# Layer planner: post-processing of dense projections delayed by a configurable lag, and the first two query projections interleaved

A Trainium2 kernel in raw Bass, reviewed for correctness before it was run.

## The reference

~~~python
import jax, jax.numpy as jnp
from jax import lax
import numpy as np
D_MODEL = 1024
BATCH = 1
SEQ = 512
DEPTH = 2
HEAD_DIM = 64
N_HEADS_SB = 4
N_HEADS_FOX = 4
DIL_PATTERNS = ((128, 1), (512, 4), (2048, 16))
N_HEADS_PER_DIL = 4
N_HEADS_DIL = N_HEADS_PER_DIL * len(DIL_PATTERNS)
N_HEADS_MEM = 4
N_MEM = 256
N_BRANCH = 4
Q_BLOCK = 128
ROPE_THETA = 10000.0
EPS = 1e-6
NEG_BIG = -1e4
W_SB = N_HEADS_SB * HEAD_DIM
W_FOX = N_HEADS_FOX * HEAD_DIM
W_DILQKV = N_HEADS_DIL * HEAD_DIM
W_DIL = N_HEADS_PER_DIL * HEAD_DIM
W_MEM = N_HEADS_MEM * HEAD_DIM
IN_SPLITS = (W_SB,) * 4 + (W_FOX,) * 4 + (N_HEADS_FOX,) + (W_DILQKV,) * 3 + (W_DIL, W_MEM, W_MEM, N_BRANCH * D_MODEL)
D_IN = 4 * W_SB + 4 * W_FOX + N_HEADS_FOX + 3 * W_DILQKV + W_DIL + 2 * W_MEM + N_BRANCH * D_MODEL
kernel_name = 'hybrid_sb_fox_dilated_mem_gated'
F32 = jnp.float32
def rms_norm(x, g):
    x32 = x.astype(F32)
    y = x32 * lax.rsqrt(jnp.mean(x32 * x32, axis=-1, keepdims=True) + EPS)
    return (y * g.astype(F32)).astype(x.dtype)
def heads(t, n):
    return t.reshape(t.shape[:-1] + (n, HEAD_DIM))
def rope(x):
    S = x.shape[1]
    half = HEAD_DIM // 2
    inv = ROPE_THETA ** (-jnp.arange(half, dtype=F32) / half)
    ang = jnp.arange(S, dtype=F32)[:, None] * inv[None, :]
    cos = jnp.cos(ang)[None, :, None, :]
    sin = jnp.sin(ang)[None, :, None, :]
    x32 = x.astype(F32)
    x1, x2 = x32[..., :half], x32[..., half:]
    return jnp.concatenate([x1 * cos - x2 * sin, x2 * cos + x1 * sin], axis=-1).astype(x.dtype)
def stick_breaking_attention(q, k, v):
    B, S, H, _ = q.shape
    q = q * HEAD_DIM ** -0.5
    nb = S // Q_BLOCK
    outs = []
    for i in range(nb):
        n = i + 1
        qb = q[:, i * Q_BLOCK:(i + 1) * Q_BLOCK]
        kb, vb = k[:, :n * Q_BLOCK], v[:, :n * Q_BLOCK]
        z = jnp.einsum('bqhd,bkhd->bhqk', qb, kb, preferred_element_type=F32)
        qpos = i * Q_BLOCK + jnp.arange(Q_BLOCK)
        valid = jnp.arange(n * Q_BLOCK)[None, :] < qpos[:, None]
        z = jnp.where(valid, z, NEG_BIG).reshape(B, H, Q_BLOCK, n, Q_BLOCK)
        log_keep = jax.nn.log_sigmoid(-z)
        r_local = lax.cumsum(log_keep, axis=4, reverse=True)
        totals = r_local[..., 0]
        r_later = lax.cumsum(totals, axis=3, reverse=True) - totals
        a = jnp.exp(z + r_local + r_later[..., None]).reshape(B, H, Q_BLOCK, n * Q_BLOCK)
        outs.append(jnp.einsum('bhqk,bkhd->bqhd', a.astype(v.dtype), vb))
    return jnp.concatenate(outs, axis=1)
def forgetting_attention(q, k, v, log_f):
    B, S, H, _ = q.shape
    q = q * HEAD_DIM ** -0.5
    nb = S // Q_BLOCK
    Fk = jnp.transpose(lax.cumsum(log_f, axis=1), (0, 2, 1))[:, :, None, :]
    outs = []
    for i in range(nb):
        n = i + 1
        qb = q[:, i * Q_BLOCK:(i + 1) * Q_BLOCK]
        kb, vb = k[:, :n * Q_BLOCK], v[:, :n * Q_BLOCK]
        s = jnp.einsum('bqhd,bkhd->bhqk', qb, kb, preferred_element_type=F32) - Fk[..., :n * Q_BLOCK]
        qpos = i * Q_BLOCK + jnp.arange(Q_BLOCK)
        valid = jnp.arange(n * Q_BLOCK)[None, :] <= qpos[:, None]
        p = jax.nn.softmax(jnp.where(valid, s, -jnp.inf), axis=-1)
        outs.append(jnp.einsum('bhqk,bkhd->bqhd', p.astype(v.dtype), vb))
    return jnp.concatenate(outs, axis=1)
def dilated_window_attention(q, k, v, window, dilation):
    B, S, H, _ = q.shape
    scale = HEAD_DIM ** -0.5
    n_back = window // dilation
    L = S // dilation
    nb = -(-L // Q_BLOCK)
    Lp = nb * Q_BLOCK
    Bd = B * dilation
    def strided(t):
        t = t.reshape(B, L, dilation, H, HEAD_DIM).transpose(0, 2, 1, 3, 4)
        return t.reshape(Bd, L, H, HEAD_DIM)
    def band(t):
        t = jnp.pad(strided(t), ((0, 0), (Q_BLOCK, Lp - L), (0, 0), (0, 0)))
        t = t.reshape(Bd, nb + 1, Q_BLOCK, H, HEAD_DIM)
        return jnp.concatenate([t[:, :-1], t[:, 1:]], axis=2)
    qs = jnp.pad(strided(q), ((0, 0), (0, Lp - L), (0, 0), (0, 0))).reshape(Bd, nb, Q_BLOCK, H, HEAD_DIM)
    kb, vb = band(k), band(v)
    s = jnp.einsum('bnqhd,bnkhd->bnhqk', qs, kb, preferred_element_type=F32) * scale
    i = jnp.arange(Q_BLOCK)[:, None]
    c = jnp.arange(2 * Q_BLOCK)[None, :]
    dist = i + Q_BLOCK - c
    u_key = (jnp.arange(nb) * Q_BLOCK - Q_BLOCK)[:, None, None] + c[None]
    valid = (dist >= 0) & (dist <= n_back) & (u_key >= 0)
    s = jnp.where(valid[None, :, None], s, -jnp.inf)
    m = jnp.max(s, axis=-1, keepdims=True)
    p = jnp.exp(s - m)
    denom = jnp.sum(p, axis=-1, keepdims=True)
    o = jnp.einsum('bnhqk,bnkhd->bnqhd', (p / denom).astype(v.dtype), vb)
    lse = (m + jnp.log(denom))[..., 0]
    def unstrided(t):
        t = t[:, :L].reshape((B, dilation, L) + t.shape[2:])
        return jnp.swapaxes(t, 1, 2).reshape((B, S) + t.shape[3:])
    o = unstrided(o.reshape(Bd, Lp, H, HEAD_DIM))
    lse = unstrided(jnp.swapaxes(lse, 2, 3).reshape(Bd, Lp, H))
    return o, lse
def dilated_mixture(q, k, v):
    outs, lses = [], []
    for g, (window, dilation) in enumerate(DIL_PATTERNS):
        sl = slice(g * N_HEADS_PER_DIL, (g + 1) * N_HEADS_PER_DIL)
        o, lse = dilated_window_attention(q[:, :, sl], k[:, :, sl], v[:, :, sl], window, dilation)
        outs.append(o)
        lses.append(lse)
    w = jax.nn.softmax(jnp.stack(lses), axis=0)
    o = jnp.sum(w[..., None] * jnp.stack(outs).astype(F32), axis=0)
    return o.astype(q.dtype)
def memory_cross_attention(q, km, vm):
    s = jnp.einsum('bqhd,bmhd->bhqm', q, km, preferred_element_type=F32) * HEAD_DIM ** -0.5
    p = jax.nn.softmax(s, axis=-1)
    return jnp.einsum('bhqm,bmhd->bqhd', p.astype(vm.dtype), vm)
def hybrid_layer(x, mem, ln_g, mem_ln_g, qk_g, w_in, b_forget, w_mem_kv,
                 w_br_sb, w_br_fox, w_br_dil, w_br_mem, w_out):
    B, S, _ = x.shape
    h = rms_norm(x, ln_g)
    u = jnp.einsum('bsd,de->bse', h, w_in)
    split_idx = np.cumsum(IN_SPLITS)[:-1].tolist()
    (q_sb, k_sb, v_sb, z_sb, q_fx, k_fx, v_fx, z_fx, f_fx,
     q_dl, k_dl, v_dl, z_dl, q_mm, z_mm, gate_logits) = jnp.split(u, split_idx, axis=-1)
    o_sb = stick_breaking_attention(heads(q_sb, N_HEADS_SB), heads(k_sb, N_HEADS_SB),
                                    heads(v_sb, N_HEADS_SB)).reshape(B, S, W_SB)
    log_f = jax.nn.log_sigmoid((f_fx + b_forget).astype(F32))
    o_fx = forgetting_attention(rms_norm(heads(q_fx, N_HEADS_FOX), qk_g[0]),
                                rms_norm(heads(k_fx, N_HEADS_FOX), qk_g[1]),
                                heads(v_fx, N_HEADS_FOX), log_f).reshape(B, S, W_FOX)
    o_dl = dilated_mixture(rope(rms_norm(heads(q_dl, N_HEADS_DIL), qk_g[2])),
                           rope(rms_norm(heads(k_dl, N_HEADS_DIL), qk_g[3])),
                           heads(v_dl, N_HEADS_DIL)).reshape(B, S, W_DIL)
    mkv = jnp.einsum('bmd,de->bme', rms_norm(mem, mem_ln_g), w_mem_kv)
    km, vm = jnp.split(mkv, 2, axis=-1)
    o_mm = memory_cross_attention(rms_norm(heads(q_mm, N_HEADS_MEM), qk_g[4]),
                                  rms_norm(heads(km, N_HEADS_MEM), qk_g[5]),
                                  heads(vm, N_HEADS_MEM)).reshape(B, S, W_MEM)
    y_sb = jnp.einsum('bsc,cd->bsd', o_sb * jax.nn.silu(z_sb), w_br_sb)
    y_fx = jnp.einsum('bsc,cd->bsd', o_fx * jax.nn.silu(z_fx), w_br_fox)
    y_dl = jnp.einsum('bsc,cd->bsd', o_dl * jax.nn.silu(z_dl), w_br_dil)
    y_mm = jnp.einsum('bsc,cd->bsd', o_mm * jax.nn.silu(z_mm), w_br_mem)
    g = jax.nn.sigmoid(gate_logits.astype(F32)).astype(x.dtype).reshape(B, S, N_BRANCH, D_MODEL)
    merged = g[:, :, 0] * y_sb + g[:, :, 1] * y_fx + g[:, :, 2] * y_dl + g[:, :, 3] * y_mm
    return x + jnp.einsum('bsd,de->bse', merged, w_out)
def setup_inputs(seed: int = 0) -> dict:
    key = jax.random.key(seed)
    ks = jax.random.split(key, 13)
    def nrm(k, shape, fan_in):
        return jax.random.normal(k, shape, F32) * fan_in ** -0.5
    return {
        'x': jax.random.normal(ks[0], (BATCH, SEQ, D_MODEL), F32),
        'mem': jax.random.normal(ks[1], (BATCH, N_MEM, D_MODEL), F32),
        'ln_gain': 1.0 + 0.02 * jax.random.normal(ks[2], (DEPTH, D_MODEL), F32),
        'mem_ln_gain': 1.0 + 0.02 * jax.random.normal(ks[3], (DEPTH, D_MODEL), F32),
        'qk_gain': 1.0 + 0.02 * jax.random.normal(ks[4], (DEPTH, 6, HEAD_DIM), F32),
        'w_in': nrm(ks[5], (DEPTH, D_MODEL, D_IN), D_MODEL),
        'b_forget': jax.random.uniform(ks[6], (DEPTH, N_HEADS_FOX), F32, 2.0, 6.0),
        'w_mem_kv': nrm(ks[7], (DEPTH, D_MODEL, 2 * W_MEM), D_MODEL),
        'w_br_sb': nrm(ks[8], (DEPTH, W_SB, D_MODEL), W_SB),
        'w_br_fox': nrm(ks[9], (DEPTH, W_FOX, D_MODEL), W_FOX),
        'w_br_dil': nrm(ks[10], (DEPTH, W_DIL, D_MODEL), W_DIL),
        'w_br_mem': nrm(ks[11], (DEPTH, W_MEM, D_MODEL), W_MEM),
        'w_out': nrm(ks[12], (DEPTH, D_MODEL, D_MODEL), D_MODEL),
    }
def reference(x, mem, ln_gain, mem_ln_gain, qk_gain, w_in, b_forget, w_mem_kv,
              w_br_sb, w_br_fox, w_br_dil, w_br_mem, w_out):
    for l in range(DEPTH):
        x = hybrid_layer(x, mem, ln_gain[l], mem_ln_gain[l], qk_gain[l], w_in[l], b_forget[l],
                         w_mem_kv[l], w_br_sb[l], w_br_fox[l], w_br_dil[l], w_br_mem[l], w_out[l])
    return x
_drawn_inputs = setup_inputs
def setup_inputs(seed=0):
    import zlib
    import numpy as np
    out = dict(_drawn_inputs(seed))
    spreads = {}
    factors = {'ln_gain': 5.208, 'mem_ln_gain': 8.0, 'qk_gain': 8.0}
    for name, (base, spread) in spreads.items():
        noise = np.random.default_rng([zlib.crc32(name.encode()), seed]).standard_normal(out[name].shape)
        drawn = base * np.exp(spread * noise) if base else spread * noise
        out[name] = __import__('jax').numpy.asarray(drawn.astype(out[name].dtype))
    for name, factor in factors.items():
        out[name] = (out[name] * factor).astype(out[name].dtype)
    return out
~~~

## The kernel before

This version passed the check below.

Parts that the change does not touch are left out, as marked.

~~~python
from contextlib import ExitStack
import concourse.bass as bass
import numpy as np
from concourse import mybir
P = 128
D = 1024
S = 512
MEM = 256
DEPTH = 2
KT = D // P
HALF = KT // 2
TT = S // P
HD = 64
NH = 4
NG = 3
STRIDE = 4
ROPE_THETA = 10000.0
EPS = 1e-6
NEG = -1e30
EXP_CAP = 1e19
RAW_SLOTS = 4
SPLIT_SLOTS = 4
P_SLOTS = 3
ROOM = 5
F32 = mybir.dt.float32
F32R = mybir.dt.float32r
ALU = mybir.AluOpType
ACT = mybir.ActivationFunctionType
AX = mybir.AxisListType
DIL, SB, MM, FOX = "dil", "sb", "mem", "fox"
BRANCHES = (DIL, SB, MM, FOX)
W = NH * HD
COLS = {
# ... lines 34 to 39 left out
D_IN = GATE0 + 4 * D
GATE_ORDER = {SB: 0, FOX: 1, DIL: 2, MM: 3}
GAIN = {(FOX, "q"): 0, (FOX, "k"): 1, (DIL, "q"): 2, (DIL, "k"): 3, (MM, "q"): 4, (MM, "k"): 5}
N_ATT = {DIL: (4, 4), MM: (2, 2), FOX: (3, 4)}
class Tile:
    def __init__(self, kind, branch, idx):
        self.kind, self.branch, self.idx = kind, branch, idx
        self.items = []
        self.n = 0
        self.width = MEM if kind in ("mk", "mv") else S
# ... lines 50 to 52 left out
    @property
    def rope(self):
        return self.kind in "qk" and self.branch == DIL
    @property
    def raw(self):
        return self.kind not in ("g", "y", "o")
def plan_layer():
    steps, tiles, stream = [], [], []
    def add(kind, *args):
        steps.append((kind, *args))
    def source(t):
        if t.kind in ("mk", "mv"):
            return [("kv", h, (t.idx + 2 * (t.kind == "mv")) * P) for h in range(2)]
# ... lines 66 to 70 left out
            return [("out", h, t.idx * P) for h in range(2)]
        return [("in", h, COLS[t.branch][t.kind] + t.idx * P) for h in range(2)]
    def source_tiles(item):
        return 2 if stream[item][0] in BRANCHES else HALF
    def new(kind, branch=None, idx=0):
        t = Tile(kind, branch, idx)
        t.n = len(tiles)
        for s in source(t):
            t.items.append(len(stream))
            stream.append(s)
        tiles.append(t)
        return t
    def scores(b):
        if b == SB:
            order = [(p, j, e) for p in range(2) for j in reversed(range(TT)) for e in range(2)]
            for s in range(len(order) + 4):
                for kind, lag in (("sb_z", 0), ("sb_sum", 3), ("sb_pv", 4), ("sb_plus", 1), ("sb_soft", 0)):
                    if 0 <= s - lag < len(order):
                        yield (kind, *order[s - lag])
                if s >= 4 and order[s - 4][1:] == (0, 1):
                    yield ("pair", b, order[s - 4][0])
            return
        rows, cols = N_ATT[b]
        for h in range(NH):
            for c in range(rows):
                yield ("row", b, h, c)
        yield from [("room",)] * ROOM
        yield ("max", b)
        yield from [("room",)] * ROOM
        order = [(h, c) for h in range(NH) for c in range(cols)]
        later = []
        for s in range(len(order) + 2):
            if s < len(order):
                yield ("col", b, *order[s])
            if later:
                yield later.pop(0)
            if s >= 2:
                yield ("pv", b, *order[s - 2])
                h, c = order[s - 2]
                if c == cols - 1:
                    yield ("fin", b, h)
                    later += [("inv", b, h), ("fin2", b, h)]
                    if h % 2:
                        later.append(("pair", b, h // 2))
        yield from later
    last = [None, None]
    def dense(group, others=()):
        others = list(others)
        places = sum(source_tiles(n) for t in group for n in t.items)
        done = given = 0
        for t in group:
            for h, item in enumerate(t.items):
                add("split", item + SPLIT_SLOTS - 1)
                for i in range(source_tiles(item)):
                    add("mm", t, h, i)
                    done += 1
                    while given * places < len(others) * done:
                        steps.append(others[given])
                        given += 1
                if h == 0 and last[0]:
                    add("post2", last[0])
                    if last[1] and last[1].rope:
                        add("post4", last[1])
                if h == len(t.items) - 1:
                    add("post1", t)
                    if last[0]:
                        add("post3", last[0])
                    last[:] = t, last[0]
    def pair_of(kind, b):
        return [new(kind, b, i) for i in range(2)]
    for kt in range(KT):
        add("h", kt)
        if kt % 2 and kt // 2 < SPLIT_SLOTS - 1:
            add("split", kt // 2)
    add("h_end")
    dense([new("q", DIL, 0)])
    dense([new("q", DIL, i) for i in range(1, 6)], [("mem_square",), ("mem_scale",)] + [("mem_t", c) for c in range(4)])
    dense([new("k", DIL, i) for i in range(6)] + [new("v", DIL, i) for i in range(6)] + pair_of("z", DIL))
    dense(pair_of("mk", MM) + pair_of("mv", MM))
    dense(pair_of("z", SB) + pair_of("q", SB) + pair_of("k", SB) + pair_of("v", SB)
          + pair_of("z", MM) + [new("f", FOX)] + pair_of("q", MM) + pair_of("k", FOX), [*scores(DIL), *scores(SB)] + [("room",)] * 6)
    dense(pair_of("q", FOX) + pair_of("v", FOX) + pair_of("z", FOX) + [new("g", DIL, dt) for dt in range(KT)],
          [*scores(MM), *scores(FOX)])
    for dt in range(KT):
        dense([new("g", SB, dt)] + ([new("y", FOX, dt - 1)] if dt else []))
        dense([new("g", MM, dt), new("y", DIL, dt), new("y", SB, dt)])
        dense([new("g", FOX, dt), new("y", MM, dt)])
    dense([new("y", FOX, KT - 1)])
    dense([new("o", None, dt) for dt in range(KT)])
    add("x_sum")
    add("post2", last[0])
    add("post3", last[0])
    steps = [s for s in steps if s[0] != "split" or s[1] < len(stream)]
    return steps, tiles, stream
class Signal:
    def __init__(self, sem, keys):
        self.sem = sem
        self.n = {k: i + 1 for i, k in enumerate(keys)}
        assert len(self.n) == len(keys)
    def of(self, key):
        return self.sem, self.n[key]
class Ring:
    def __init__(self, n, users):
        self.n, self.users = n, users
        self.at = {u[0]: i for i, u in enumerate(users)}
    def slot(self, user):
        return self.at[user] % self.n
    def before(self, user):
        i = self.at[user] - self.n
        return self.users[i][1].of(self.users[i][2]) if i >= 0 else None
def constants():
    i = np.arange(P)
    k, q = i[:, None], i[None, :]
    pack = [
        k == q,
        k // HD == q // HD,
        np.ones((P, P)),
        k >= q,
        k < q,
        NEG * (k > q), NEG * (k >= q), NEG * (k < q), NEG * ((k > q) | ((q - k) % STRIDE != 0)),
    ]
    square = np.stack([np.broadcast_to(a, (P, P)).astype(np.float32) for a in pack], 1)
    pick = np.zeros((NH, NH, P), np.float32)
    pick[np.arange(NH), np.arange(NH)] = 1.0
    inv = np.float32(ROPE_THETA) ** (-np.arange(HD // 2, dtype=np.float32) / np.float32(HD // 2))
    ang = inv.astype(np.float32)[:, None] * np.arange(S, dtype=np.float32)[None]
    cos, sin = np.cos(ang), np.sin(ang)
    rope = np.stack([np.concatenate([cos, cos] * 2), np.concatenate([-sin, sin] * 2)], 1)
    return dict(square=square, pick=pick, rope=rope.astype(np.float32))
IDENT, HEADSUM, ONES, LATER, EARLIER, M_CAUSAL, M_STRICT, M_BAND, M_COMB = range(9)
def build(nc, x_in, mem_in_dram, ln_gain, mem_ln_gain, qk_gain, w_in, b_forget, w_mem_kv, w_br, w_out,
          c_square, c_pick, c_rope, out):
    steps, tiles, stream = plan_layer()
    n_items = len(stream)
    of_kind = lambda kind: [s[1:] for s in steps if s[0] == kind]
    x_dram = nc.dram_tensor("x_scratch", (P, KT * S), F32, kind="Internal").ap()
    ctx = ExitStack()
    with ctx:
        def sb(name, shape, dt=F32):
            return ctx.enter_context(nc.sbuf_tensor(name, shape, dt))
        def bank(name):
            return ctx.enter_context(nc.psum_tensor(name, [P, 512], F32))
        def sem(name):
            return ctx.enter_context(nc.semaphore(name))
        h_hi = sb("h_hi", [P, KT, S], F32R)
        h_lo = sb("h_lo", [P, KT, S], F32R)
        w_raw = sb("w_raw", [P, RAW_SLOTS, HALF * P])
        w_hi = sb("w_hi", [P, SPLIT_SLOTS, HALF * P], F32R)
        w_lo = sb("w_lo", [P, SPLIT_SLOTS, HALF * P], F32R)
        dq_hi, dq_lo, dk_hi, dk_lo = (sb(n, [P, 6, S], F32R) for n in ("dq_hi", "dq_lo", "dk_hi", "dk_lo"))
        sq_hi, sq_lo, sk_hi, sk_lo = (sb(n, [P, 2, S], F32R) for n in ("sq_hi", "sq_lo", "sk_hi", "sk_lo"))
# ... lines 222 to 234 left out
        o_norm = sb("o_norm", [P, S])
        rope = sb("rope", [P, 2, S])
        headsum = sb("headsum", [P, P])
        ones = sb("ones", [P, P])
# ... lines 239 to 283 left out
        T = bank("turn")
        R = [bank("score0"), bank("score1")]
# ... lines 286 to 302 left out
        def lsem(name):
            layer_sems.append(sem(name))
            return layer_sems[-1]
        def signal(name, keys):
            return Signal(lsem(name), list(keys))
        def posts(i, test):
            return [s[1].n for s in steps if s[0] == f"post{i}" and test(s[1])]
        def last_y(t):
            return (t.kind, t.branch, t.idx) == ("y", FOX, KT - 1)
# ... lines 312 to 316 left out
        v_tiles = [t.n for t in tiles if t.kind in ("v", "mv")]
        gates = [s[1].n for s in steps if (s[0] == "post1" and s[1].kind == "g")
                 or (s[0] == "post2" and s[1].kind == "z")]
        layer_done = lsem("layer_done")
        ln_placed = lsem("ln_placed")
# ... lines 322 to 355 left out
        rope_done = signal("rope_done", rope_tiles)
        qk_hi_ready = signal("qk_hi_ready", [s[1].n for s in steps if (s[0] == "post1" and plain(s[1]))
                                             or (s[0] in ("post3", "post4") and s[1].normed and s[1].rope == (s[0] == "post4"))])
        qk_lo_ready = signal("qk_lo_ready", [s[1].n for s in steps if (s[0] == "post2" and plain(s[1]))
                                             or (s[0] in ("post3", "post4") and s[1].normed and s[1].rope == (s[0] == "post4"))])
        v_turned = signal("v_turned", v_tiles)
        v_ready = signal("v_ready", v_tiles)
# ... lines 363 to 404 left out
        sb_pv_done = signal("sb_pv_done", sbk)
        assert layer_sems[-1].num - layer_sems[0].num + 1 == len(layer_sems)
        def bank_taken(t):
            if t.raw:
# ... lines 409 to 425 left out
        normed_users, turned_users = [], []
        for s in steps:
            if s[0] == "post2" and s[1].normed:
                normed_users.append((s[1].n, rope_done if s[1].branch == DIL else qk_lo_ready, s[1].n))
                if s[1].branch == DIL:
                    turned_users.append((s[1].n, qk_lo_ready, s[1].n))
            elif s[0] == "post2" and s[1].kind == "f":
                normed_users.append((s[1].n, f_sum, "scan"))
                turned_users.append((s[1].n, f_turned, 0))
            elif s == ("max", DIL):
                turned_users.append(("max", max_ready, DIL))
            elif s[0] == "fin" and s[1] == DIL:
                normed_users.append((s, o_ready, s[1:]))
                turned_users.append((s, o_kept, (s[2], 1)))
        normed_ring, turned_ring = Ring(1, normed_users), Ring(1, turned_users)
        gated_ring = Ring(2, [(n, y_added, n) for n in y_added.n] + [(tile_at["y", FOX, KT - 1], last_m, "sum")])
        turn_users, score_users, probs_users = [], [], []
        out_users = [[], [], []]
        for s in steps:
            if s[0] == "x_sum":
                turn_users.append(("x_sum", x_rstd, "ln"))
            elif s[0] == "post2" and s[1].normed:
                turn_users.append((s[1].n, rstd_ln, s[1].n))
            elif s[0] == "post2" and s[1].n in v_turned.n:
                turn_users.append((s[1].n, v_ready, s[1].n))
            elif s[0] == "post3" and s[1].kind == "f":
                turn_users.append((s[1].n, f_col_ready, 0))
            elif s == ("max", DIL):
                turn_users += [(("max", DIL, 0), max_kept, DIL), (("max", DIL, 1), max_ready, DIL)]
            elif s[0] == "max":
                turn_users.append((("max", s[1], 0), max_ready, s[1]))
            elif s[0] == "mem_t":
                score_users.append((s, mem_full, s[1]))
            elif s[0] == "row":
                score_users.append((s, row_max, s[1:]))
            elif s[0] == "col":
                score_users.append((s, p_ready, s[1:]))
                probs_users.append((s[1:], pv_done, s[1:]))
            elif s[0] == "sb_z":
                score_users.append((s, z_kept, s[1:]))
            elif s[0] == "sb_sum":
                probs_users.append((s[1:], sb_pv_done, s[1:]))
                if s[2] == TT - 1:
                    out_users[1 + s[3]].append(((SB, s[1]), log_a, (s[1], 0, s[3])))
            if s[0] == "sb_pv" and s[2:] == (TT - 1, 0):
                out_users[0].append(((SB, s[1]), pair_gated, (SB, s[1])))
            if s[0] == "pv" and s[3] == 0:
                b, h = s[1], s[2]
                if b == DIL:
                    out_users[h % 2].append(((b, h), o_kept, (h, 1)))
                    out_users[2].append(((b, h), o_kept, (h, 0)))
                else:
                    out_users[h % 2].append(((b, h), o_ready, (b, h)))
        turn_ring, score_ring, probs_ring = Ring(1, turn_users), Ring(2, score_users), Ring(P_SLOTS, probs_users)
        out_ring = [Ring(1, u) for u in out_users]
        sb_n = {k: i for i, k in enumerate(sbk)}
        block = ctx.enter_context(nc.Block())
        def wait(eng, what):
# ... lines 484 to 494 left out
        def item_width(n):
            return (2 if stream[n][0] in BRANCHES else HALF) * P
        def token_stage(i):
            return (flat(raw[:, :, :]), flat(sig[:, :, :]), mem_tok[:, 0, :], mem_tok[:, 1, :])[i]
# ... lines 499 to 513 left out
        def _(sp):
# ... lines 515 to 521 left out
            sp.dma_start(headsum[:, :], c_square[:, HEADSUM, :]).then_inc(const_in, 16)
            sp.dma_start(rope[:, :, :], c_rope).then_inc(const_in, 16)
            stage = flat(probs[:, :, :])
            sp.dma_start(stage[:, P:7 * P].rearrange("p (a b) -> p a b", b=P), c_square[:, LATER:, :])\
# ... lines 526 to 528 left out
            with sp.Fori(0, DEPTH) as l:
# ... lines 530 to 536 left out
                saves = {RAW_SLOTS + 2 * kt: kt for kt in range(KT)}
                backs = {tiles[tile_at["y", DIL, kt]].items[-1] + 6: kt for kt in range(KT)}
                for n, (name, half, col) in enumerate(stream):
                    if n >= RAW_SLOTS:
                        sp.wait_ge(*w_lo_ready.of(n - RAW_SLOTS))
# ... lines 542 to 544 left out
                    else:
                        full = {"in": w_in, "kv": w_mem_kv, "out": w_out}[name]
                        src = full[l, :, half * HALF:(half + 1) * HALF, col:col + P]
                        dst = w_raw[:, n % RAW_SLOTS, :].rearrange("p (k c) -> p k c", k=HALF)
                    sp.dma_start(dst, src).then_inc(w_in_sem[n % RAW_SLOTS], 16)
                    if n == RAW_SLOTS - 1:
# ... lines 551 to 569 left out
        def _(pe):
            def mm(o, lhsT, rhs, start=False, stop=False):
                return nc.tensor.matmul(o, lhsT, rhs, start=start, stop=stop, skip_group_check=True)
            def three(o, wh, wl, xh, xl, start, stop):
                mm(o, wh, xh, start=start)
                mm(o, wh, xl)
                return mm(o, wl, xh, stop=stop)
            def first_sums(i):
                for a in range(2):
                    n = 2 * i + a
                    pe.wait_ge(first_squares, n + 1)
                    for k in range(4):
                        last = mm(T[:, i * P:(i + 1) * P], ones[:, :],
                                  first_square_place[n % 5][:, k * P:(k + 1) * P], start=n == 0 and k == 0,
                                  stop=n == 2 * TT - 1 and k == 3)
# ... lines 585 to 604 left out
            with pe.Fori(0, DEPTH) as l:
# ... lines 606 to 611 left out
                def operand(t, kt):
                    if t.kind in ("mk", "mv"):
                        once(mem_lo_ready.of(kt // 2))
                        c = slice(kt % HALF * MEM, (kt % HALF + 1) * MEM)
                        return mem_hi[kt // HALF][:, c], mem_lo[kt // HALF][:, c]
                    if t.kind == "y":
                        once(og_lo_ready.of((t.branch, kt)))
# ... lines 619 to 624 left out
                def times(ap, n):
                    return ap[:, None, :].to_broadcast((P, n, P))
                def qk_there(kind, branch, idx):
                    once(qk_lo_ready.of(tile_at[kind, branch, idx]))
                for s in steps:
                    kind = s[0]
                    if kind == "x_sum":
                        wait(pe, turn_ring.before("x_sum"))
                        pe.wait_ge(*x_summed.of(KT - 2))
                        mm(T[:, :], ones[:, :], turned[:, :], start=True)
                        pe.wait_ge(*x_squares.of(KT - 1))
                        mm(T[:, :], ones[:, :], x_square_place(KT - 1), stop=True).then_inc(x_total.sem, 1)
                    elif kind == "mem_t":
                        c = s[1]
                        once(mem_scaled.of(1))
# ... lines 640 to 644 left out
                        last.then_inc(mem_turned.sem, 1)
                    elif kind == "mm":
                        t, half, i = s[1:]
                        n = t.items[half]
                        o = dense_bank[dense_ring.slot(t.n)][:, 0:t.width]
                        parts = item_width(n) // P
                        if half == 0 and i == 0:
                            wait(pe, dense_ring.before(t.n))
                        if i == 0:
                            pe.wait_ge(*w_lo_ready.of(n))
                        xh, xl = operand(t, half * HALF + i)
                        wh = w_hi[:, n % SPLIT_SLOTS, i * P:(i + 1) * P]
                        wl = w_lo[:, n % SPLIT_SLOTS, i * P:(i + 1) * P]
                        last = three(o, wh, wl, xh, xl, half == 0 and i == 0, half == len(t.items) - 1 and i == parts - 1)
                        if i == parts - 1:
                            last.then_inc(w_used.sem, 1)
                    elif kind == "post2" and s[1].normed:
                        t = s[1]
                        wait(pe, turn_ring.before(t.n))
                        pe.wait_ge(*squared.of(t.n))
                        mm(T[:, 0:t.width], headsum[:, :], square[:, square_ring.slot(t.n), 0:t.width], start=True, stop=True)\
                            .then_inc(head_summed.sem, 1)
                    elif kind == "post2" and s[1].n in v_turned.n:
                        t = s[1]
                        wait(pe, turn_ring.before(t.n))
# ... lines 670 to 675 left out
                        last.then_inc(v_turned.sem, 1)
                    elif kind == "post3" and s[1].kind == "f":
                        wait(pe, turn_ring.before(s[1].n))
                        pe.wait_ge(*f_sum.of("scan"))
# ... lines 680 to 683 left out
                    elif kind == "row":
# ... lines 685 to 687 left out
                        bank_ = R[score_ring.slot(s)]
                        def mask(at, which, stop=True):
                            return mm(bank_[:, at:at + P], rc(which), rc(IDENT), stop=stop)
                        if b == FOX:
                            qk_there("q", b, pair)
                            qk_there("k", b, pair)
                            once(f_rounded.of(0))
                            for qt, at in (((3, 0),), ((2, 0), (0, 3 * P)), ((1, 0),))[c]:
                                width = (qt + 1) * P
                                mm(bank_[:, at:at + width], sq_hi[rows, pair, qt * P:(qt + 1) * P],
                                   dk_hi[rows, k_first[FOX] + pair, 0:width], start=True)
                                mm(bank_[:, at:at + width], pick[:, h, :], forget_r[:, 0:width])
                                last = mask(at + qt * P, M_CAUSAL)
                        elif b == MM:
                            qk_there("q", b, pair)
                            qk_there("mk", b, pair)
                            for i in range(2):
                                qt = 2 * c + i
                                last = mm(bank_[:, i * MEM:(i + 1) * MEM], dq_hi[rows, pair, qt * P:(qt + 1) * P],
                                          mk_hi[rows, pair, :], start=True, stop=True)
                        elif c < 2:
                            qk_there("q", b, pair)
                            qk_there("k", b, pair)
                            for qt, at in (((1, 0), (2, 2 * P)), ((3, 0), (0, 2 * P)))[c]:
                                first = max(qt - 1, 0)
                                width = (qt - first + 1) * P
                                mm(bank_[:, at:at + width], dq_hi[rows, pair, qt * P:(qt + 1) * P],
                                   dk_hi[rows, pair, first * P:(qt + 1) * P], start=True)
                                if qt:
                                    mask(at, M_BAND, False)
                                last = mask(at + width - P, M_CAUSAL)
                        else:
                            for i in range(2):
                                r = 2 * (c - 2) + i
                                for g in (1, 2):
# ... lines 723 to 725 left out
                                    at = (2 * i + g - 1) * P
                                    mm(bank_[:, at:at + P], dq_hi[rows, tile, r:S:STRIDE],
                                       dk_hi[rows, tile, r:S:STRIDE], start=at == 0)
                            blocks = bank_[:, :].rearrange("p (i g k) -> p g i k", i=2, g=2)
                            for g in (1, 2):
                                last = mm(blocks[:, g - 1], rc(M_CAUSAL if g == 1 else M_COMB), times(rc(IDENT), 2), stop=True)
                        last.then_inc(row_done.sem, 1)
                    elif kind == "max":
                        b = s[1]
                        pe.wait_ge(*row_max.of((b, NH - 1, N_ATT[b][0] - 1)))
                        for order in range(2 if b == DIL else 1):
                            wait(pe, turn_ring.before(("max", b, order)))
                            for i in range(TT):
                                last = nc.tensor.transpose(T[0:NH, i * P:(i + 1) * P], negmax[:, order, i, :], ident)
                            last.then_inc(max_turned.sem, 1)
                    elif kind == "col":
# ... lines 742 to 748 left out
                        def products(at, width, tile, keys, queries):
                            key_tile = tile + k_first[b]
                            three(bank_[:, at:at + width], kh[rows, key_tile, keys], kl[rows, key_tile, keys],
                                  qh[rows, tile, queries], ql[rows, tile, queries], at == 0, False)
                        def less_maximum(at, width, row, stop=False):
                            return mm(bank_[:, at:at + width], pick[:, h, :], row, stop=stop)
                        def masked(at, blocks):
                            n = int(np.prod(blocks.shape[1:])) // P
                            o = bank_[:, at:at + n * P]
                            if len(blocks.shape) == 3:
                                o = o.rearrange("p (a c) -> p a c", c=P)
                            return mm(o, rc(IDENT), blocks, stop=True)
                        causal_band = rconst[:, M_CAUSAL - 2:M_BAND - 1:M_BAND - M_CAUSAL, :]
                        if b == FOX:
# ... lines 763 to 765 left out
                        elif b == MM:
                            products(0, S, pair, slice(c * P, (c + 1) * P), slice(0, S))
                            last = less_maximum(0, S, negmax_r[:, :], stop=True)
                        elif c < 2:
                            for i in range(2):
# ... lines 771 to 775 left out
                        else:
# ... lines 777 to 779 left out
                            strided = negmax_r[:, :].rearrange("p (u r) -> p r u", r=STRIDE)
                            mm(bank_[:, :].rearrange("p (r u) -> p r u", r=STRIDE), pick[:, h, :], strided)
                            last = masked(0, times(rc(M_CAUSAL if g == 1 else M_COMB), STRIDE))
                        last.then_inc(col_done.sem, 1)
                    elif kind == "pv":
# ... lines 785 to 798 left out
                        if b == FOX:
                            last = mm(ob[:, c * P:S], values(vt, c, tile_at["v", b, pair]), pr[:, 0:S - c * P],
                                      start=c == 0, stop=c == TT - 1)
                        elif b == MM:
                            last = mm(ob[:, :], values(vm, c, tile_at["mv", b, pair]), pr[:, :], start=c == 0, stop=c == 1)
                        elif c < 2:
                            for i in range(2):
                                j = 2 * c + i
                                end = min((j + 2) * P, S)
                                last = mm(ob[:, j * P:end], values(vd[:, 0], j, tile_at["v", b, pair]),
                                          pr[:, 2 * i * P:2 * i * P + end - j * P], start=j == 0, stop=j == TT - 1)
                        else:
                            g = c - 1
                            for r in range(STRIDE):
                                last = mm(A1[:, r * P:(r + 1) * P], values(vd[:, g], r, tile_at["v", b, 2 * g + pair]),
                                          pr[:, r * P:(r + 1) * P], start=(g, r) == (1, 0), stop=g == 2)
                        last.then_inc(pv_done.sem, 1)
                    elif kind == "sb_z":
# ... lines 817 to 823 left out
                        three(bank_[:, 0:sb_width(j)], sk_hi[rows, p, keys], sk_lo[rows, p, keys], sq_hi[rows, p, queries],
                              sq_lo[rows, p, queries], True, False)
                        mm(bank_[:, 0:P], rc(IDENT), rc(M_STRICT), stop=True).then_inc(z_done.sem, 1)
                    elif kind == "sb_sum":
                        p, j, e = key = s[1:]
# ... lines 829 to 832 left out
                        a = (A0, A1)[e][:, j * P:S]
                        mm(a, rc(LATER), keep_hi[:, n, 0:sb_width(j)], start=j == TT - 1)
                        mm(a, rc(LATER), keep_lo[:, n, 0:sb_width(j)], stop=j == 0).then_inc(sum_done.sem, 1)
                    elif kind == "sb_pv":
                        p, j, e = key = s[1:]
# ... lines 838 to 841 left out
                        if j:
                            a = (A0, A1)[e][:, j * P:S]
                            mm(a, rc(EARLIER), keep_hi[:, n, 0:sb_width(j)])
                            mm(a, rc(EARLIER), keep_lo[:, n, 0:sb_width(j)])
                        once(v_ready.of(tile_at["v", SB, p]))
                        mm(O[rows_of(e), j * P:S], vt[:, j, p, 2 * e, :],
                           probs[:, probs_ring.slot(key), 0:sb_width(j)], start=j == TT - 1, stop=j == 0)\
                            .then_inc(sb_pv_done.sem, 1)
# ... lines 850 to 859 left out
        def _(act):
# ... lines 861 to 873 left out
            with act.Fori(0, DEPTH) as l:
                def log_exp(t):
# ... lines 876 to 878 left out
                    act.activation(sig_place(t), sig_place(t), ACT.Exp, scale=-1.0).then_inc(sig_ready.sem, 1)
                for s in steps:
                    kind = s[0]
                    if kind == "split":
# ... lines 883 to 887 left out
                        act.activation(w_hi[:, n % SPLIT_SLOTS, c], w_raw[:, n % RAW_SLOTS, c], ACT.Copy)\
                            .then_inc(w_hi_ready.sem, 1)
                    elif kind == "post1" and s[1].kind == "o":
                        kt = s[1].idx
                        act.wait_ge(*x_new.of(kt))
# ... lines 893 to 923 left out
                    elif kind == "post1" and s[1].kind in ("z", "g"):
# ... lines 925 to 933 left out
                        else:
                            act.wait_ge(*w_used.of(t.items[-1]))
                            src = dense_bank[dense_ring.slot(t.n)][:, :]
                        act.activation(sig_place(t), src, ACT.Exp, scale=-1.0).then_inc(sig_exp.sem, 1)
# ... lines 938 to 941 left out
                    elif kind == "post1" and s[1].normed:
                        t = s[1]
                        bank_ = dense_bank[dense_ring.slot(t.n)]
                        wait(act, square_ring.before(t.n))
                        act.wait_ge(*w_used.of(t.items[-1]))
                        act.activation(square[:, square_ring.slot(t.n), 0:t.width], bank_[:, 0:t.width], ACT.Square)
                        wait(act, raw_ring.before(t.n))
# ... lines 949 to 958 left out
                    elif kind in ("post3", "post4") and s[1].normed and s[1].rope == (kind == "post4"):
                        t = s[1]
                        done, src = (rope_done, turned) if t.n in rope_done.n else (normed_ready, normed)
                        act.wait_ge(*done.of(t.n))
                        act.activation(qk_place(t)[0], src[:, 0:t.width], ACT.Copy).then_inc(qk_hi_ready.sem, 1)
                    elif kind == "post1" and plain(s[1]):
# ... lines 965 to 1061 left out
        def _(dve):
# ... lines 1063 to 1070 left out
            def add_squares(squares, summed, kt):
                dve.wait_ge(squares, kt + 1)
                if kt >= 2:
                    dve.wait_ge(summed, kt - 1)
                dve.tensor_tensor(turned[:, :], turned[:, :], x_square_place(kt), ALU.add).then_inc(summed, 1)
            dve.wait_ge(ident_in, 16)
            dve.wait_ge(const_in, 16 * (4 + DEPTH))
# ... lines 1078 to 1082 left out
            with dve.Fori(0, DEPTH) as l:
# ... lines 1084 to 1091 left out
                for s in steps:
# ... lines 1093 to 1121 left out
                    elif kind == "post1":
# ... lines 1123 to 1129 left out
                        if t.raw:
                            wait(dve, raw_ring.before(t.n))
                        dve.wait_ge(*w_used.of(t.items[-1]))
                        if t.kind == "f":
                            dve.tensor_scalar(raw[0:NH, raw_ring.slot(t.n), :], bank_[0:NH, :], bias_f, None, ALU.add)\
# ... lines 1135 to 1147 left out
                        elif t.kind == "y":
# ... lines 1149 to 1153 left out
                            if last_y(t):
                                a = acc[t.idx % 2][:, :]
                                dve.wait_ge(*y_gated.of(t.n))
                                dve.wait_ge(*y_added.of(tile_at["y", MM, t.idx]))
                                dve.tensor_tensor(a, a, gated[gated_ring.slot(t.n)], ALU.add).then_inc(last_m.sem, 1)
                        else:
                            if t.idx == 0:
# ... lines 1161 to 1207 left out
                    elif kind == "post2" and s[1].kind == "f":
# ... lines 1209 to 1214 left out
                        dve.wait_ge(*f_sum.of("relu"))
                        dve.tensor_tensor(normed[0:NH, :], normed[0:NH, :], square[0:NH, square_ring.slot(s[1].n), :], ALU.add).then_inc(f_sum.sem, 1)
                        dve.wait_ge(*f_sum.of("softplus"))
                        dve.tensor_tensor_scan(turned[0:NH, :], normed[0:NH, :], normed[0:NH, :], 0.0, ALU.add, ALU.max)\
# ... lines 1219 to 1323 left out
        def _(pool):
# ... lines 1325 to 1327 left out
            with pool.Fori(0, DEPTH) as l:
                for s in steps:
# ... lines 1330 to 1362 left out
                    elif kind == "post3" and s[1].n in cos_done.n and s[1].normed:
                        t = s[1]
                        pool.wait_ge(*halves_turned.of(t.n))
                        pool.tensor_tensor(normed[:, :], normed[:, :], rope[:, 0, :], ALU.mult).then_inc(cos_done.sem, 1)
                    elif kind == "post1" and s[1].kind == "y" and s[1].branch != DIL and not last_y(s[1]):
                        t = s[1]
# ... lines 1369 to 1372 left out
                        a = acc[t.idx % 2][:, :]
                        pool.tensor_tensor(a, a, gated[gated_ring.slot(t.n)], ALU.add).then_inc(y_added.sem, 1)
                    elif kind == "post3" and s[1].kind == "y" and s[1].branch == FOX and not last_y(s[1]):
                        t = s[1]
# ... lines 1377 to 1392 left out
def kernel(x, mem, ln_gain, mem_ln_gain, qk_gain, w_in, b_forget, w_mem_kv,
# ... lines 1394 to 1410 left out
    ap = {k[3:]: nc.dram_tensor(k, v.shape, mybir.dt.from_np(v.dtype), kind="ExternalInput").ap()
          for k, v in arrays.items()}
    result = nc.dram_tensor("result", (S, D), F32, kind="ExternalOutput").ap()
# ... lines 1414 to 1423 left out
~~~

## The change

The planner replaces the fixed `last` pair with `waiting` queues, so a projection's normalisation stages can trail its matmuls by one or two tiles. A lag of 2 on the dilated q and k tiles should keep the tensor engine from waiting on square, head-sum, rstd and rope work. The first two dilated q tiles run abreast, so each normalised slice of h feeds two matmul groups as it becomes available. Later groups return to a lag of 1, and the loops over `waiting` drain the extra tile.

~~~diff
--- before.py
+++ after.py
@@ -112,41 +112,60 @@
                     later += [("inv", b, h), ("fin2", b, h)]
                     if h % 2:
                         later.append(("pair", b, h // 2))
         yield from later
-    last = [None, None]
-    def dense(group, others=()):
+    waiting = {2: [], 3: [], 4: []}
+    def dense(group, others=(), lag=1, abreast=False):
         others = list(others)
         places = sum(source_tiles(n) for t in group for n in t.items)
         done = given = 0
-        for t in group:
-            for h, item in enumerate(t.items):
+        if abreast:
+            pairs = [(a, h) for h in range(2) for a in group]
+            for n, (a, h) in enumerate(pairs):
+                item = group[0].items[0] + n
+                stream[item] = source(a)[h]
+                a.items[h] = item
+            order = [(a, h, i) for h in range(2) for i in range(HALF) for a in group]
+        else:
+            order = [(t, h, i) for t in group for h, item in enumerate(t.items) for i in range(source_tiles(item))]
+        for t, h, i in order:
+            item = t.items[h]
+            if i == 0:
                 add("split", item + SPLIT_SLOTS - 1)
-                for i in range(source_tiles(item)):
-                    add("mm", t, h, i)
-                    done += 1
-                    while given * places < len(others) * done:
-                        steps.append(others[given])
-                        given += 1
-                if h == 0 and last[0]:
-                    add("post2", last[0])
-                    if last[1] and last[1].rope:
-                        add("post4", last[1])
-                if h == len(t.items) - 1:
-                    add("post1", t)
-                    if last[0]:
-                        add("post3", last[0])
-                    last[:] = t, last[0]
+            add("mm", t, h, i)
+            done += 1
+            while given * places < len(others) * done:
+                steps.append(others[given])
+                given += 1
+            if i < source_tiles(item) - 1:
+                continue
+            if h == 0:
+                rope = waiting[4]
+                waiting[4] = []
+                while len(waiting[2]) >= lag:
+                    waiting[3].append(waiting[2].pop(0))
+                    add("post2", waiting[3][-1])
+                for r in rope:
+                    add("post4", r)
+            if h == len(t.items) - 1:
+                add("post1", t)
+                for r in waiting[3]:
+                    add("post3", r)
+                waiting[4] += [r for r in waiting[3] if r.rope]
+                waiting[3] = []
+                waiting[2].append(t)
     def pair_of(kind, b):
         return [new(kind, b, i) for i in range(2)]
     for kt in range(KT):
         add("h", kt)
         if kt % 2 and kt // 2 < SPLIT_SLOTS - 1:
             add("split", kt // 2)
     add("h_end")
-    dense([new("q", DIL, 0)])
-    dense([new("q", DIL, i) for i in range(1, 6)], [("mem_square",), ("mem_scale",)] + [("mem_t", c) for c in range(4)])
-    dense([new("k", DIL, i) for i in range(6)] + [new("v", DIL, i) for i in range(6)] + pair_of("z", DIL))
+    dense([new("q", DIL, i) for i in range(2)], lag=2, abreast=True)
+    dense([new("q", DIL, i) for i in range(2, 6)], [("mem_square",), ("mem_scale",)] + [("mem_t", c) for c in range(4)],
+          lag=2)
+    dense([new("k", DIL, i) for i in range(6)], lag=2)
+    dense([new("v", DIL, i) for i in range(6)] + pair_of("z", DIL))
     dense(pair_of("mk", MM) + pair_of("mv", MM))
     dense(pair_of("z", SB) + pair_of("q", SB) + pair_of("k", SB) + pair_of("v", SB)
           + pair_of("z", MM) + [new("f", FOX)] + pair_of("q", MM) + pair_of("k", FOX), [*scores(DIL), *scores(SB)] + [("room",)] * 6)
     dense(pair_of("q", FOX) + pair_of("v", FOX) + pair_of("z", FOX) + [new("g", DIL, dt) for dt in range(KT)],
@@ -157,10 +176,9 @@
         dense([new("g", FOX, dt), new("y", MM, dt)])
     dense([new("y", FOX, KT - 1)])
     dense([new("o", None, dt) for dt in range(KT)])
     add("x_sum")
-    add("post2", last[0])
-    add("post3", last[0])
+    assert all(t.kind == "o" for t in waiting[2])
     steps = [s for s in steps if s[0] != "split" or s[1] < len(stream)]
     return steps, tiles, stream
 class Signal:
     def __init__(self, sem, keys):
~~~

## The check

The check is the build for the chip, then a run in the instruction-level simulator with its race detector on. The run must end, and the outputs must be finite and agree with the reference within bounds. The ways it can end:

A. it passes
B. a data race: two accesses to the same memory (SBUF, PSUM or DRAM) that nothing orders, a PSUM bank conflict among them
C. a semaphore race: a wait that different increments can meet, or an increment or clear that is not ordered with a wait and can change what the wait sees
D. deadlock or hang: instructions wait on each other for ever, whether the build finds the cycle, the simulator stops, or the run times out
E. NaN or inf turns up in an output or on the way
F. wrong values: finite, but they differ from the reference by more than the check allows
G. a read of memory that was never written or still holds another tile's data, or an access out of bounds
H. the build refuses the kernel: no space, an operand or instruction that the hardware rules do not allow, or a check of the builder such as low-precision accumulation
I. the chip stops the program with an error

## The review, before the run

**Abreast start.** `pairs` gives items 0..3 as (q0,h0), (q1,h0), (q0,h1), (q1,h1), so q0.items=[0,2] and q1.items=[1,3].
- Splits are issued 3, 4, 5, 6 after the initial 0, 1, 2, still in order.
- Split 4 reuses slot 0 and needs item 0 used. PE reaches that with only items 0 and 1 split, so there is no cycle.
- `w_used` rises at (q0,0,3), (q1,0,3), (q0,1,3), (q1,1,3), which is item order. `w_used.of(t.items[-1])` for q0 is count 3, after its last matmul.
- PSUM: eight banks less T, R0, R1, O, A0 and A1 leaves two dense banks. q0 and q1 take one each, with `start` once per bank. Safe.

**Lag 1.** It reproduces the old order: post2(j-1), post4(j-2), post1(j), post3(j-1). Safe.

**Lag 2, steady state.** post2(j), post4(j-1), post1(j+2), post3(j), post2(j+1), post4(j). The order among post2, post3 and post4 is unchanged; only post1 runs one tile earlier. Raw appears to have two slots, since `flat(raw[:, :, :])` holds a token row. post1(j+2) then needs the release by post2(j), which comes before it. Two square slots would work the same way.

**End of layer.** The dropped post2 and post3 belong to the last `o` tile, which is neither normed, v, f, z nor y in any visible branch. Probably safe.

**Lag 2 to lag 1 (least trusted).** After k5, `waiting[2]` is [k4,k5] and `waiting[4]` is [k3]. At v0's first half, `while len(waiting[2]) >= lag` pops both. The emitted order is:

post2(k4), post2(k5), post4(k3), post1(v0), post3(k4), post3(k5), post2(v0), post4(k4), post4(k5).

Previously, post3(j) always came before post2(j+1), and post4(j) before post3(j+1). Both orders are now broken, and both scratch buffers have one slot: `normed_ring, turned_ring = Ring(1, normed_users), Ring(1, turned_users)`.

- `normed`: k5 waits for `rope_done` of k4. That needs Pool's cosine product, which sits in post3(k4): `pool.wait_ge(*halves_turned.of(t.n))`, then `.then_inc(cos_done.sem, 1)`. The Pool branch for post3 does only the cosine, so the sine product and the add most likely sit on DVE in post3. If DVE writes `normed` in post2, it stops at post2(k5), waiting on its own later post3(k4). If Pool writes it there, Pool stops in front of its own cosine for k4.
- `turned`: k5's halves wait for `qk_lo_ready` of k4, which is issued in post4(k4). Pool's post3(k5) waits for those halves before Pool can reach post4(k4). The low part subtracts two tensors, so it falls to DVE or Pool. On Pool it closes a cycle directly. On DVE it is behind DVE's own k5 halves or rope add.
- Halves on ACT would not help. ACT's high part for k4 is in post4(k4), after post3(k5), and the low part needs it.

Could the omitted lines escape this? Writing `normed` in post3 still leaves the `turned` cycle. An add on Pool in post4(k4) would lie behind Pool's blocked post3(k5). Every placement that fits the visible branches and the old working order has a cycle. PE later stalls as well, because dense banks and weight slots stop being released.

**Races.** The ring waits are rebuilt from the new steps, so reuse stays guarded. The trouble is that the waits cannot be met. Reuse of the staging buffers at layer start is still behind the h dependencies that PE waits on before its last q0 matmuls.

**Numerics, shapes.** Each tile's accumulation order and its operands are unchanged.

Chances: A 6, B 3, C 1, D 86, E 0, F 2, G 1, H 1, I 0.

Forecast: D

## The result

The version deadlocked.

~~~text
DeadlockException: Deadlock detected!
simulate(): machine quiescent with 42 timeline(s) still parked — deadlock:
  core 0 I-1765: parked on DeviceAcquire { device: Engine { engine: PE, component: WAIT_STAGE }, role: OTHER, parts: DeviceParts { mask: 65535, mode: 0 } }
  core 0 I-1765: parked on SemWait { wait: SyncWait { sync_type: semaphore, id: 145, ant_name: Some("raw_ready"), wait_mode: sem_ge_imm, wait_value: Some(1), wait_reg: None }, receive_overhead_ns: 29 }
  core 0 I-1766: parked on DeviceAcquire { device: Engine { engine: PE, component: WAIT_STAGE }, role: OTHER, parts: DeviceParts { mask: 65535, mode: 0 } }
  core 0 I-1767: parked on DeviceAcquire { device: Engine { engine: PE, component: WAIT_STAGE }, role: OTHER, parts: DeviceParts { mask: 65535, mode: 0 } }
  core 0 I-1768: parked on DeviceAcquire { device: Engine { engine: PE, component: WAIT_STAGE }, role: OTHER, parts: DeviceParts { mask: 65535, mode: 0 } }
  core 0 I-1770: parked on DeviceAcquire { device: Engine { engine: PE, component: WAIT_STAGE }, role: OTHER, parts: DeviceParts { mask: 65535, mode: 0 } }
  core 0 I-1771: parked on DeviceAcquire { device: Engine { engine: PE, component: WAIT_STAGE }, role: OTHER, parts: DeviceParts { mask: 65535, mode: 0 } }
  core 0 I-1772: parked on DeviceAcquire { device: Engine { engine: PE, component: WAIT_STAGE }, role: OTHER, parts: DeviceParts { mask: 65535, mode: 0 } }
  core 0 I-1773: parked on DeviceAcquire { device: Engine { engine: PE, component: WAIT_STAGE }, role: OTHER, parts: DeviceParts { mask: 65535, mode: 0 } }
  core 0 I-5289: parked on SemWai
~~~

## The repair

A later version passed the same check. Against the failing version:

~~~diff
--- before.py
+++ after.py
@@ -135,19 +135,19 @@
             done += 1
             while given * places < len(others) * done:
                 steps.append(others[given])
                 given += 1
             if i < source_tiles(item) - 1:
                 continue
             if h == 0:
                 rope = waiting[4]
                 waiting[4] = []
-                while len(waiting[2]) >= lag:
+                while len(waiting[2]) >= lag and not (waiting[3] and waiting[3][-1].rope and waiting[2][0].rope):
                     waiting[3].append(waiting[2].pop(0))
                     add("post2", waiting[3][-1])
                 for r in rope:
                     add("post4", r)
             if h == len(t.items) - 1:
                 add("post1", t)
                 for r in waiting[3]:
                     add("post3", r)
                 waiting[4] += [r for r in waiting[3] if r.rope]
~~~

## Why

**The fault.** In the failing version the lag drops from 2 to 1 at one place: the `dense` call for the six dilated v tiles follows the call for the six dilated k tiles. At that point `waiting[2]` holds k4 and k5. At the end of v0's first half, `while len(waiting[2]) >= lag:` runs with lag 1 and pops both. The plan then reads, for every engine:

post2(k4), post2(k5), post4(k3), post1(v0), post3(k4), post3(k5), post2(v0), post4(k4), post4(k5).

The version before always placed post3 of one tile ahead of post2 of the next. Lag 2 in its steady state keeps that order. Only this double pop breaks it.

The scratch tiles cannot bear it. `normed_ring, turned_ring = Ring(1, normed_users), Ring(1, turned_users)` gives each of them one slot. A dilated tile holds `normed` until `rope_done` and `turned` until `qk_lo_ready`. So k5 may write `normed` only after `rope_done` of k4.

**Order of events.** The planner's rings enter k5 as a user of `normed` at post2(k5). Pool's cosine product for k4 belongs to post3(k4), which comes later. The write of `normed` is in lines left out. If DVE makes it in post2, and also takes part in k4's rope in post3, DVE stands in post2(k5) waiting for `rope_done` of k4. Its own share of that work lies behind post1(v0), so the semaphore never rises.

The tool text fits this. PE is parked on `raw_ready` with wait value 1. The first tile in the plan that is raw and not normed is v0, and its post2 on PE turns a raw tile. DVE's post1 branch handles raw tiles under `if t.raw:`. In code order post1(v0) comes after post2(k5) and before post2(v0). DVE stuck in post2(k5) therefore leaves `raw_ready` at 0, and PE waits for it at post2(v0). The later PE instructions parked on the WAIT_STAGE are queued behind that one.

**The repair.** The added condition is `not (waiting[3] and waiting[3][-1].rope and waiting[2][0].rope)`. At v0 it pops k4 and stops, because k5 is also a rope tile. post3(k4) follows at the end of v0. At v1 `waiting[3]` is empty, so k5 is popped. v0 may follow in the same pass because it is not a rope tile. The order becomes:

post2(k4), post4(k3), post1(v0), post3(k4), post2(k5), post2(v0), post4(k4), post1(v1), post3(k5), post3(v0), post2(v1), post4(k5).

post3(k4) again precedes post2(k5), and post4(k4) precedes post3(k5). This cures the fault: the order that closed the cycle is no longer emitted, and no wait was removed. In the lag-2 groups `waiting[3]` is empty when the loop starts and at most one tile is popped, so the condition changes nothing there.

The abreast start, lag 2 itself and the dropped post2 and post3 at the end of the layer stand unchanged in the version that passed. None of them caused the failure by itself; lag 2 only left the backlog of two that the transition drained.

**Not settled.** The tool text breaks off after the PE entries, so the stuck instructions of DVE, ACT and Pool are not shown. The keys of `raw_ready` and the writers of `normed` and `turned` are in lines left out. Whether the `normed` or the `turned` slot stops an engine first is therefore an inference; the PE wait favours `normed` on DVE.

## On a chip

The fault would hang the chip as well, because the waits are part of the program and not a rule of the checker. This rests on the code's order and on two pages of the Trainium skill: "Debugging Trainium Hangs" names an unsatisfiable set of semaphore waits as a cause of kernel hangs, and "PSUM — Partial Sum Buffer" states that the VectorE queue is strict FIFO, so a later post3 cannot overtake a waiting post2.

## The review in hindsight

The review was right, and its letter was D. The deciding step was to list the steps emitted where lag falls from 2 to 1. It saw that `while len(waiting[2]) >= lag` "pops both", and compared the result with the one-slot rings for `normed` and `turned`. It also cleared the abreast start, the steady lag 2 and the end of the layer, and all three stand in the version that passed.

One detail was off: "PE later stalls as well, because dense banks and weight slots stop being released." The tool shows PE parked on `raw_ready` at value 1, which fits post2(v0) waiting for a raw tile that the stalled engine never produced. The review's own list has post1(v0) between post2(k5) and post3(k4), so this nearer stall could have been read from it.

"Every placement that fits the visible branches and the old working order has a cycle" is wider than the printed lines can prove. The repair does confirm the transition as the cause.

## What to carry to other kernels

When a planner's delay between stages becomes a parameter, write out the step order where the parameter changes, not only the steady state, because draining a backlog can emit two tiles' early stages in a row. Compare that order with the depth of every ring the stages share: with one slot, on every engine that both waits for the slot and has a share in freeing it, the releasing stage of one tile must stand before the acquiring stage of the next. Reuse waits rebuilt from the new plan keep the data ordered, but they do not ensure that the waits can be met.
